# A change to a kernel

A Trainium2 kernel in Tile. Each change is traced through the code before it is run; then its result is given, and at the end why.

## The inputs

From the reference program:

~~~python
D_MODEL = 1024
BATCH = 1
SEQ = 2048
DEPTH = 1
N_META = 16
D_SSD = D_MODEL
SSD_HEAD_DIM = 64
SSD_HEADS = D_SSD // SSD_HEAD_DIM
SSD_GROUPS = 4
SSD_STATE = 128
SSD_CONV_K = 4
SSD_CHUNK = 128
SSD_CONV_DIM = D_SSD + 2 * SSD_GROUPS * SSD_STATE
GLA_HEADS = 4
GLA_DK = D_MODEL // 2
GLA_DV = D_MODEL
GLA_HEAD_K = GLA_DK // GLA_HEADS
GLA_HEAD_V = GLA_DV // GLA_HEADS
GLA_GATE_RANK = 16
GLA_GATE_TEMP = 16.0
GLA_CHUNK = 64
N_BRANCH = 2
D_BRANCH = D_MODEL
IN_WIDTHS = (
    D_SSD,
    SSD_CONV_DIM,
    SSD_HEADS,
    GLA_DK,
    GLA_DK,
    GLA_DV,
    GLA_DV,
    GLA_GATE_RANK,
    N_BRANCH * D_MODEL,
)
N_IN = sum(IN_WIDTHS)
EPS = 1e-6
kernel_name = "hybrid_ssd_gla_gated_merge"
_drawn_inputs = setup_inputs
def setup_inputs(seed: int = 0) -> dict:
    key = jax.random.key(seed)
    ks = jax.random.split(key, 16)
    f32 = jnp.float32
    nrm = jax.random.normal
    x = nrm(ks[0], (BATCH, SEQ, D_MODEL), f32)
    meta_tokens = nrm(ks[1], (N_META, D_MODEL), f32)
    norm_w = 1.0 + 0.02 * nrm(ks[2], (DEPTH, D_MODEL), f32)
    w_in = nrm(ks[3], (DEPTH, D_MODEL, N_IN), f32) * D_MODEL ** -0.5
    conv_w = nrm(ks[4], (DEPTH, SSD_CONV_K, SSD_CONV_DIM), f32) * SSD_CONV_K ** -0.5
    conv_b = 0.02 * nrm(ks[5], (DEPTH, SSD_CONV_DIM), f32)
    dt_init = jnp.exp(jax.random.uniform(ks[6], (DEPTH, SSD_HEADS), f32,
                                         minval=math.log(1e-3), maxval=math.log(1e-1)))
    dt_bias = dt_init + jnp.log(-jnp.expm1(-dt_init))
    a_log = jnp.log(jax.random.uniform(ks[7], (DEPTH, SSD_HEADS), f32, minval=1.0, maxval=16.0))
    d_skip = 1.0 + 0.1 * nrm(ks[8], (DEPTH, SSD_HEADS), f32)
    ssd_norm_w = 1.0 + 0.02 * nrm(ks[9], (DEPTH, D_SSD), f32)
    gla_gate_w2 = nrm(ks[10], (DEPTH, GLA_GATE_RANK, GLA_DK), f32) * GLA_GATE_RANK ** -0.5
    gla_gate_b = 0.5 * nrm(ks[11], (DEPTH, GLA_DK), f32)
    gla_norm_w = 1.0 + 0.02 * nrm(ks[12], (DEPTH, GLA_HEAD_V), f32)
    w_branch = nrm(ks[13], (DEPTH, N_BRANCH, D_BRANCH, D_MODEL), f32) * D_BRANCH ** -0.5
    w_out = nrm(ks[14], (DEPTH, D_MODEL, D_MODEL), f32) * D_MODEL ** -0.5
    final_norm_w = 1.0 + 0.02 * nrm(ks[15], (D_MODEL,), f32)
    return {"x": x, "meta_tokens": meta_tokens, "norm_w": norm_w, "w_in": w_in,
            "conv_w": conv_w, "conv_b": conv_b, "dt_bias": dt_bias, "a_log": a_log,
            "d_skip": d_skip, "ssd_norm_w": ssd_norm_w, "gla_gate_w2": gla_gate_w2,
            "gla_gate_b": gla_gate_b, "gla_norm_w": gla_norm_w, "w_branch": w_branch,
            "w_out": w_out, "final_norm_w": final_norm_w}
def setup_inputs(seed=0):
    import zlib
    import numpy as np
    out = dict(_drawn_inputs(seed))
    spreads = {}
    factors = {'norm_w': 3.013,
     'conv_b': 19.448,
     'ssd_norm_w': 200.0,
     'gla_norm_w': 106.192,
     'final_norm_w': 23.433,
     'd_skip': 62.073}
    for name, (base, spread) in spreads.items():
        noise = np.random.default_rng([zlib.crc32(name.encode()), seed]).standard_normal(out[name].shape)
        drawn = base * np.exp(spread * noise) if base else spread * noise
        out[name] = __import__('jax').numpy.asarray(drawn.astype(out[name].dtype))
    for name, factor in factors.items():
        out[name] = (out[name] * factor).astype(out[name].dtype)
    return out
~~~

## The kernel

This version passes the check below. Parts that the changes do not touch are left out, as marked.

~~~python
from contextlib import ExitStack
import concourse.bass as bass
import concourse.tile as tile
from concourse import mybir
from concourse._compat import with_exitstack
F32 = mybir.dt.float32
F32R = mybir.dt.float32r
BF16 = mybir.dt.bfloat16
U8 = mybir.dt.uint8
AF = mybir.ActivationFunctionType
ALU = mybir.AluOpType
P = 128
D = 1024
KT = 8
META = 16
BLK = 512
NCH = BLK // P
SG = 4
GH = 4
NH = 16
EPS = 1e-6
NWR = 3
NSQ = 5
NT4 = 5
NACT = 8
NC1 = 6
LEVELS = (64, 32, 16, 8, 4, 2)
NMSK = len(LEVELS) + 1
QSCALE = 128.0 ** -0.5
ITEMP = 1.0 / 16.0
T_SSD = 0
T_GLA = 16
T_GATE = 32
@with_exitstack
def trunk_kernel(ctx: ExitStack, tc: tile.TileContext, xm, xmt, w_feat, w_tok, w_zm, w_br, w_o,
                 cf32, cmsk, pvec, fnw, hvec, gw2, out):
    nc = tc.nc
    seq = xm.shape[0] - META
    nblk = seq // BLK
    cnt = [0]
    def mk(pool, shape, dt, tag, **kw):
        cnt[0] += 1
        return pool.tile(shape, dt, tag=tag, name=f"{tag}_{cnt[0]}", **kw)
    base = ctx.enter_context(tc.tile_pool(name="base", bufs=1))
    wdram = ctx.enter_context(tc.tile_pool(name="wdram", bufs=1, space=bass.MemoryType.DRAM))
    dpool = ctx.enter_context(tc.tile_pool(name="dpool", bufs=2, space=bass.MemoryType.DRAM))
    mhalf = base.tile([P, 4], F32, name="mhalf")
    nc.vector.memset(mhalf, -0.5)
    def left(name):
        return wdram.tile([P, BLK], F32, tag=name, name=name, bufs=1)
    u_left = [[left(f"u_{b}_{kt}") for kt in range(KT)] for b in range(nblk)]
    y_left = [[[left(f"y{n}_{b}_{kt}") for kt in range(KT)] for b in range(nblk)] for n in range(2)]
    HB = BLK // 2
    UNIT = 2 * BLK
    nsb = seq // UNIT
    def make_sums(pool, tag, nb, braw, sums, j, c, store):
        cs = slice(c * HB, (c + 1) * HB)
        pair = [mk(pool, [P, 512], F32, tag, bufs=nb).rearrange("p (i c) -> p i c", i=2) for _ in range(2)]
        for r, (k, t) in zip((t[:, i] for t in pair for i in range(2)), ((0, 1), (0, 0), (1, 1), (1, 0))):
            nc.sync.dma_start(r, braw(4 * k + j, t)[:, cs])
        yield
        (b12, b11), (b22, b21) = [(t[:, 0], t[:, 1]) for t in pair]
        for o, x, y in ((b11, b12, b11), (b12, b22, b12), (b22, b22, b11), (b21, b21, b22)):
            nc.gpsimd.tensor_tensor(o, x, y, op=ALU.subtract)
        yield
        for dst, src in zip(sums, pair):
            store.dma_start(dst[j][:, :, cs], src)
    def new_sums(name):
        return [[wdram.tile([P, 2, BLK], F32, tag=f"{name}_t{i}_{j}", name=f"{name}_t{i}_{j}", bufs=1)
                 for j in range(4)] for i in range(2)]
    def braw_u(s):
        return lambda k, t: u_left[2 * s + t][k]
    def braw_y(n, s):
        return lambda k, t: y_left[n][2 * s + t][k]
    def braw_o(k, t):
        return w_o[t, :, k * BLK:(k + 1) * BLK]
# ... lines 77 to 90 left out
    upool = inputs.enter_context(tc.tile_pool(name="upool", bufs=2))
    wpool = inputs.enter_context(tc.tile_pool(name="wpool", bufs=3))
    first = ctx.enter_context(ExitStack())
    def pool1(name, bufs):
        return first.enter_context(tc.tile_pool(name=name, bufs=bufs, side="right"))
    bpool, wk, sm, const = pool1("bpool", 1), pool1("wk", 2), pool1("sm", 4), pool1("const", 1)
    pj = ctx.enter_context(tc.tile_pool(name="pj", bufs=3, space=bass.MemoryType.PSUM))
    pt = ctx.enter_context(tc.tile_pool(name="pt", bufs=3, space=bass.MemoryType.PSUM))
    pc = ctx.enter_context(tc.tile_pool(name="pc", bufs=2, space=bass.MemoryType.PSUM))
    def bank(pool, tag):
        return mk(pool, [P, 512], F32, tag)
    cst = const.tile([P, 4, P], F32, name="cst")
# ... lines 103 to 105 left out
    pv = const.tile([P, 118], F32, name="pv")
# ... lines 107 to 113 left out
    ones_r = const.tile([P, P], F32R, name="ones_r")
# ... lines 115 to 118 left out
    s_ssd = const.tile([P, SG, 256], F32, name="s_ssd")
    s_gla = const.tile([P, GH, 256], F32, name="s_gla")
    tails = const.tile([P, 16, 3], F32, name="tails")
    nc.vector.memset(tails, 0.0)
    kept, unsaved = {}, []
    def load_w(key, src):
        n = src.shape[-1]
        hl = mk(wpool, [P, 2, 512], F32R, "whl", bufs=4)[:, :, :n]
        if key in kept:
            nc.sync.dma_start(hl.bitcast(F32), kept[key])
        else:
            save(2)
            raw = raws.pop(key) if key in raws else load_raw(src)
            nc.scalar.activation(hl[:, 0], raw, AF.Copy)
            nc.gpsimd.tensor_tensor(hl[:, 1], raw, hl[:, 0].bitcast(F32), op=ALU.subtract)
            kept[key] = wdram.tile([P, 2, n], F32, tag="k_" + key, name="k_" + key, bufs=1)
            unsaved.append((kept[key], hl.bitcast(F32)))
        return hl[:, 0], hl[:, 1]
    raws = {}
    def load_raw(src):
        raw = mk(wpool, [P, 512], F32, "wr", bufs=NWR)[:, :src.shape[-1]]
        nc.sync.dma_start(raw, src)
        return raw
    def save(n):
        while len(unsaved) > n:
            nc.sync.dma_start(*unsaved.pop(0))
    def accum(ps, stat, mov, first, last, **kw):
        (sh, sl), (mh, ml) = stat, mov
        nc.tensor.matmul(ps, sh, mh, start=first, stop=False, **kw)
        nc.tensor.matmul(ps, sh, ml, start=False, stop=False, **kw)
        nc.tensor.matmul(ps, sl, mh, start=False, stop=last, **kw)
    def proj_feat(key, src, segs, moving):
        pss = [bank(pj, "pj") for _ in segs]
        for half in range(2):
            h, lo = load_w(f"{key}_{half}", src[:, half * 512:(half + 1) * 512])
            for k4 in range(4):
                kt = half * 4 + k4
                cs = slice(k4 * P, (k4 + 1) * P)
                for ps, (a, n) in zip(pss, segs):
                    accum(ps[:, :n], (h[:, cs], lo[:, cs]), moving(kt, a, n), kt == 0, kt == KT - 1)
        return pss
    def proj_tok(key, src, u, starts, banks, width=256, per=2, sub=None):
        nq = KT // per
        opened = set()
        for q0 in range(0, nq, 2):
            if q0 == nq // 2:
                yield
            ws = [load_w(f"{key}_{q}", src[:, q * per * width:(q + 1) * per * width]) for q in (q0, q0 + 1)]
            for i, ((bk, ps), a) in enumerate(zip(banks, starts)):
                c0 = sub if sub is not None and i >= NCH else 0
                for k2 in range(2 * per):
                    kt = q0 * per + k2
                    h, lo = ws[k2 // per]
                    cs = slice(k2 % per * width + c0, (k2 % per + 1) * width)
                    accum(ps[:, c0:width], tuple(t[:, kt, a:a + P] for t in u),
                          (h[:, cs], lo[:, cs]), bk not in opened, kt == KT - 1, skip_group_check=True)
                    opened.add(bk)
    def halves_of(pool, tag):
        bks = [bank(pool, tag) for _ in range(2)]
        return bks, [(i // 2, bks[i // 2][:, i % 2 * 256:(i % 2 + 1) * 256]) for i in range(4)]
    def rstd_of(ssq, n, scale):
        r = mk(sm, [P, 4], F32, "rstd")
        nc.vector.tensor_scalar(r[:, :n], ssq, scale, EPS, op0=ALU.mult, op1=ALU.add)
        nc.gpsimd.tensor_tensor(r[:, :n], r[:, :n], mhalf[:, :n], op=ALU.pow)
        return r
    def split(h, lo, src):
        nc.scalar.activation(h, src, AF.Copy)
        nc.vector.tensor_tensor(lo, src, h.bitcast(F32), op=ALU.subtract)
    def load_u(b):
        m0 = META if b == 0 else 0
        row0 = META - m0 + b * BLK
        tt = m0 + BLK
        pair = mk(upool, [P, 2, KT * (META + BLK)], F32R, "u")[:, :, :KT * tt]
        uh, ul = [pair[:, i].rearrange("p (k t) -> p k t", k=KT) for i in range(2)]
        def rows_rstd(r0, n, vector=False):
            ss = mk(sm, [P, 1], F32, "ss")
            if m0:
                xt = mk(wk, [P, D], F32, "tok4", bufs=NT4)
                nc.sync.dma_start(xt[:n], xm[r0:r0 + n, :])
                if vector:
                    nc.vector.scalar_tensor_tensor(xt[:n], xt[:n], 1.0, xt[:n], op0=ALU.mult, op1=ALU.mult,
                                                   accum_out=ss[:n])
                else:
                    nc.scalar.activation(xt[:n], xt[:n], AF.Square, accum_out=ss[:n])
            else:
                s2 = mk(sm, [P, 2], F32, "ss2")
                for i in range(2):
                    xt = mk(wk, [P, META + BLK], F32, "acc")[:, :BLK]
                    nc.sync.dma_start(xt, xm[r0:r0 + n, i * BLK:(i + 1) * BLK])
                    nc.scalar.activation(xt, xt, AF.Square, accum_out=s2[:, i:i + 1])
                nc.vector.tensor_tensor(ss, s2[:, 0:1], s2[:, 1:2], op=ALU.add)
# ... lines 210 to 214 left out
        if m0:
            rm_s = rows_rstd(0, META, True)
        for c in range(NCH):
            rs.append(rows_rstd(META + b * BLK + c * P, P, c % 2))
# ... lines 219 to 251 left out
    def fetch_u(b):
        next_u[b] = yield from load_u(b)
    for _ in fetch_u(0):
        pass
    nc.sync.dma_start(cst[:, 2:], cf32[:, 2:])
    hv = const.tile([P, 2, NH], F32, name="hv")
    nc.sync.dma_start(hv, hvec)
    hcw = const.tile([P, 16, 4], F32, name="hcw")
    nc.vector.tensor_scalar(hcw, conv_w, 0.5, None, op0=ALU.mult)
    hcb = const.tile([P, 16], F32, name="hcb")
    nc.vector.tensor_scalar(hcb, conv_b, 0.5, None, op0=ALU.mult)
    hsw = const.tile([P, 8], F32, name="hsw")
    nc.vector.tensor_scalar(hsw, ssd_w, 0.5, None, op0=ALU.mult)
    hgw = const.tile([P, 2], F32, name="hgw")
    nc.vector.tensor_scalar(hgw, gla_w, 0.5, None, op0=ALU.mult)
    nega = const.tile([P, NH], F32, name="nega")
    nc.scalar.activation(nega, hv[:, 1], AF.Exp)
    nc.vector.tensor_scalar(nega, nega, -1.0, None, op0=ALU.mult)
    w2 = const.tile([48, 512], F32R, name="w2")
    msk = const.tile([P, NMSK, P], U8, name="msk")
    def late_constants():
        w2r = mk(wk, [P, META + BLK], F32, "act", bufs=NACT)[:48, :512]
        for i in range(3):
            nc.sync.dma_start(w2r[16 * i:16 * i + 16, :], gw2)
        nc.scalar.activation(w2, w2r, AF.Copy)
        nc.vector.tensor_tensor(w2[32:48], w2r[32:48], w2[32:48].bitcast(F32), op=ALU.subtract)
        mstg = mk(wk, [P, D], F32, "tok4", bufs=NT4)[:, :NMSK * P]
        nc.sync.dma_start(mstg, cmsk)
        nc.vector.tensor_copy(msk.rearrange("p l t -> p (l t)"), mstg)
    class Block:
        pass
    def new_block(b, u):
        o = Block()
        o.b, o.u = b, u
        o.m0 = META if b == 0 else 0
        o.tt = o.m0 + BLK
        o.segs_all = [(0, o.tt // 2), (o.tt // 2, o.tt // 2)] if b == 0 else [(0, BLK)]
        o.segs_real = [(o.m0, BLK)]
        o.starts = [o.m0 + c * P for c in range(NCH)]
        o.chunks = ([(0, META)] if o.m0 else []) + [(a, P) for a in o.starts]
        o.ci0 = 1 if o.m0 else 0
        o.nck = len(o.chunks)
        for nm in ("tkd", "tkc", "wde", "ecu", "dec"):
            setattr(o, nm, mk(bpool, [P, 5, NH], F32, nm, bufs=2))
        o.cumd = mk(dpool, [NH, BLK], F32, "cumd")
        o.g_all = mk(bpool, [P, GH, META + BLK], F32, "g_all")
        o.alr = mk(bpool, [P, 5, 48], F32, "alr")
        o.mov = lambda kt, a, n: tuple(t[:, kt, a:a + n] for t in u)
        return o
    def dt_chain(o, psd):
        m0, nck, ci0 = o.m0, o.nck, o.ci0
        tkd, tkc, wde, ecu, dec = o.tkd, o.tkc, o.wde, o.ecu, o.dec
        def t80(tag):
            return mk(sm, [P, 5, NH], F32, tag, bufs=1)[:, :nck]
        x = t80("dx")
        for i in range(nck):
            nc.vector.tensor_tensor(x[:, i], psd[i][:, 256:272], hv[:, 0], op=ALU.add)
            nc.scalar.activation(
                o.alr[:, i].rearrange("p (r c) -> p r c", c=16),
                psd[i][:, 272:288].unsqueeze(1).to_broadcast([P, 3, 16]), AF.Copy)
        e = t80("de")
        nc.scalar.activation(e, x, AF.Abs)
        nc.scalar.activation(e, e, AF.Exp, scale=-1.0)
        w1 = t80("dw")
        nc.vector.tensor_scalar(w1, e, 1.0, None, op0=ALU.add)
        ln = t80("dl")
        nc.scalar.activation(ln, w1, AF.Ln)
        nc.vector.scalar_tensor_tensor(e, w1, 1.0, e, op0=ALU.subtract, op1=ALU.subtract)
        nc.vector.tensor_tensor(ln, ln, e, op=ALU.subtract)
        dt = tkd[:, :nck]
        nc.vector.scalar_tensor_tensor(dt, x, 0.0, ln, op0=ALU.max, op1=ALU.add)
        nc.vector.tensor_tensor(x, dt, nega.unsqueeze(1).to_broadcast([P, nck, NH]), op=ALU.mult)
        yield
        ps = bank(pt, "pt")
        nc.tensor.matmul(ps[:, :nck * NH], tri, x.rearrange("p c h -> p (c h)"), start=True, stop=True)
        nc.vector.tensor_copy(tkc[:, :nck].rearrange("p c h -> p (c h)"), ps[:, :nck * NH])
        ps = bank(pt, "pt")
        if m0:
            nc.tensor.matmul(ps[:, :NH], ones[:META], x[:META, 0], start=True, stop=True)
        nc.tensor.matmul(ps[:, ci0 * NH:nck * NH], ones, x[:, ci0:].rearrange("p c h -> p (c h)"),
                         start=True, stop=True)
        psv = ps[:, :nck * NH].rearrange("p (c h) -> p c h", h=NH)
        nc.scalar.activation(dec[:, :nck], psv, AF.Exp)
        nc.vector.tensor_tensor(wde[:, :nck], psv, tkc[:, :nck], op=ALU.subtract)
        nc.vector.tensor_scalar(wde[:, :nck], wde[:, :nck], 0.0, None, op0=ALU.min)
        nc.scalar.activation(wde[:, :nck], wde[:, :nck], AF.Exp)
        nc.vector.tensor_tensor(wde[:, :nck], wde[:, :nck], dt, op=ALU.mult)
        nc.scalar.activation(ecu[:, :nck], tkc[:, :nck], AF.Exp)
        yield
        ps = bank(pt, "pt")
        for c in range(NCH):
            nc.tensor.transpose(ps[:NH, c * P:(c + 1) * P], tkc[:, ci0 + c], ident)
        cr = mk(wk, [P, 3 + META + BLK], F32, "cin")[:NH, :BLK]
        nc.scalar.activation(cr, ps[:NH], AF.Copy)
        nc.scalar.dma_start(o.cumd, cr)
    def gates(o):
        m0, tt, chunks, g_all = o.m0, o.tt, o.chunks, o.g_all
        ast = mk(wk, [P, META + BLK], F32R, "act", bufs=NACT)[:48, :tt]
        for a, n in ([(0, META), (m0, BLK)] if m0 else [(0, BLK)]):
            ps = bank(pt, "pt")
            for i, (ca, cn) in enumerate(chunks):
                if a <= ca < a + n:
                    nc.tensor.transpose(ps[:48, ca - a:ca - a + cn], o.alr[:cn, i], ident[:cn, :cn])
            nc.scalar.activation(ast[:, a:a + n], ps[:48, :n], AF.Copy)
            nc.vector.tensor_tensor(ast[:32, a:a + n], ps[:32, :n], ast[:32, a:a + n].bitcast(F32),
                                    op=ALU.subtract)
            nc.scalar.activation(ast[:16, a:a + n], ps[:16, :n], AF.Copy)
        yield
        for h2 in range(0, GH, 2):
            gmt = mk(wk, [P, 2, META + BLK], F32, "tok4", bufs=NT4)
            for h in (h2, h2 + 1):
                gm = gmt[:, h % 2, :tt]
                gb = gate_b[:, h:h + 1]
                for i, (a, n) in enumerate(o.segs_all):
                    ps = bank(*((pt, "pt") if i else (pj, "pj")))
                    nc.tensor.matmul(ps[:, :n], w2[:, h * P:(h + 1) * P], ast[:, a:a + n],
                                     start=True, stop=True)
                    nc.vector.tensor_scalar(gm[:, a:a + n], ps[:, :n], gb, 0.0, op0=ALU.add, op1=ALU.min)
                    nc.scalar.activation(g_all[:, h, a:a + n], ps[:, :n], AF.Abs, bias=gb)
            ga = g_all[:, h2:h2 + 2, :tt]
            nc.scalar.activation(ga, ga, AF.Exp, scale=-1.0)
            nc.scalar.activation(ga, ga, AF.Ln, bias=1.0)
            yield
            for h in (h2, h2 + 1):
                nc.vector.tensor_tensor(gmt[:, h % 2, :tt], gmt[:, h % 2, :tt], g_all[:, h, :tt], op=ALU.subtract)
                for a, n in chunks:
                    nc.vector.tensor_tensor_scan(g_all[:, h, a:a + n], ones[:, :n], gmt[:, h % 2, a:a + n], 0.0,
                                                 op0=ALU.mult, op1=ALU.add)
                yield
    def ssd_proj(o, g):
        m0, tt = o.m0, o.tt
        feats = []
        zs = mk(wk, [P, NCH, 256], F32, "tok4", bufs=NT4)
        if g == 0:
            pss = [bank(*pl) for pl in [(pj, "pj")] * 3 + [(pt, "pt")] + ([(pc, "pc")] if m0 else [])]
            yield from proj_tok("zm", w_zm, o.u, o.starts + [0] * o.ci0, list(enumerate(pss)), 288, 1, 256)
            begin(dt_chain(o, pss[NCH:] + pss[:NCH]))
            done = [(ps[:, :256], zs[:, c]) for c, ps in enumerate(pss[:NCH])]
        else:
            pss, places = halves_of(pj, "pj")
            yield from proj_tok(f"z{g}", w_tok[g], o.u, o.starts, places)
            done = [(ps, zs[:, 2 * r:2 * r + 2].rearrange("p c f -> p (c f)")) for r, ps in enumerate(pss)]
        for ps, dst in done:
            nc.scalar.activation(dst, ps, AF.Tanh, scale=0.5)
            nc.vector.scalar_tensor_tensor(dst, dst, 1.0, ps, op0=ALU.add, op1=ALU.mult)
        yield
        for j in range(4):
            ti = g * 4 + j
            pss = proj_feat(f"s{ti}", w_feat[T_SSD + ti], o.segs_all, o.mov)
            cin = mk(wk, [P, 3 + META + BLK], F32, "cin")
            acc = mk(wk, [P, META + BLK], F32, "acc")[:, :tt]
            nc.scalar.activation(cin[:, 0:3], tails[:, ti, :], AF.Copy)
            for ps, (a, n) in zip(pss, o.segs_all):
                nc.scalar.activation(cin[:, 3 + a:3 + a + n], ps[:, :n], AF.Copy)
                nc.scalar.activation(acc[:, a:a + n], ps[:, :n], AF.Identity, scale=hcw[:, ti, 3:4],
                                     bias=hcb[:, ti:ti + 1])
            nc.gpsimd.tensor_copy(tails[:, ti, :], cin[:, tt:tt + 3])
            for k in range(3):
                nc.vector.scalar_tensor_tensor(acc, cin[:, k:k + tt], hcw[:, ti, k:k + 1], acc,
                                               op0=ALU.mult, op1=ALU.add)
            f = mk(wk, [P, META + BLK], F32, "act", bufs=NACT)
            nc.scalar.activation(f[:, :tt], acc, AF.Tanh)
            nc.vector.scalar_tensor_tensor(f[:, :tt], f[:, :tt], 1.0, acc, op0=ALU.add, op1=ALU.mult)
            feats.append(f)
            yield
        begin(ssd_scan(o, g, feats, zs))
    cbs = {}
    def fetch_cb(o, g, c):
        cbs[g, c] = cb = mk(wk, [P, 4, P], F32, "cb", bufs=3)
        nc.scalar.dma_start(cb, o.cumd[4 * g:4 * g + 4, c * P:(c + 1) * P].unsqueeze(0).to_broadcast([P, 4, P]))
    def ssd_scan(o, g, feats, zs):
        m0, ci0 = o.m0, o.ci0
        tkd, tkc, wde, ecu, dec = o.tkd, o.tkc, o.wde, o.ecu, o.dec
        x0, x1, bf, cf = feats
        fetch_cb(o, g, 0)
        yield
        hs = slice(4 * g, 4 * g + 4)
        def hb(t, n):
            return t.unsqueeze(2).to_broadcast([n, 4, 64])
        if m0:
            ps = bank(pt, "pt")
            for j, f in enumerate((x0, x1, bf)):
                nc.tensor.transpose(ps[:META, j * P:(j + 1) * P], f[:, :META], ident)
            xw = mk(wk, [P, 4, 64], F32, "c1", bufs=NC1)
# ... lines 436 to 439 left out
        def meta_state():
            ps = bank(pc, "pc")
            nc.tensor.matmul(ps[:, :256], btm[:META], xw[:META].rearrange("p a c -> p (a c)"),
                             start=True, stop=True)
            nc.vector.tensor_copy(s_ssd[:, g], ps[:, :256])
# ... lines 445 to 453 left out
        held = {}
# ... lines 455 to 479 left out
        def after(c):
# ... lines 481 to 484 left out
            for h in range(4):
                nc.tensor.matmul(py[:, h * 64:(h + 1) * 64], dm[:, h], xdt[:, h], start=True, stop=True)
            nc.tensor.matmul(py[:, 256:512], cf[:, a:a + P], s_ssd[:, g], start=True, stop=True)
            pst = bank(pc, "pc")
            nc.tensor.matmul(pst[:, :256], bt, xw.rearrange("p a c -> p (a c)"), start=True, stop=True)
            sv = s_ssd[:, g].rearrange("p (h c) -> p h c", c=64)
            nc.gpsimd.tensor_tensor(sv, sv, hb(dec[:, ci, hs], P), op=ALU.mult)
            nc.vector.tensor_tensor(s_ssd[:, g], s_ssd[:, g], pst[:, :256], op=ALU.add)
            yo = mk(wk, [P, 4, 64], F32, "c1", bufs=NC1)
            nc.vector.tensor_tensor(yo, py[:, 256:512].rearrange("p (h c) -> p h c", c=64),
                                    hb(ecu[:, ci, hs], P), op=ALU.mult)
            yof = yo.rearrange("p a c -> p (a c)")
            nc.vector.tensor_tensor(yof, yof, py[:, 0:256], op=ALU.add)
            nc.vector.tensor_tensor(yof, yof, yt[:, c], op=ALU.add)
            nc.vector.tensor_tensor(yt[:, c], yof, zs[:, c], op=ALU.mult)
            jk = mk(wk, [P, 256], BF16, "junk", bufs=1)
            nc.scalar.activation(jk, yt[:, c], AF.Square, accum_out=ssq[:, c:c + 1])
# ... lines 502 to 511 left out
        yield
        r = rstd_of(ssq, 4, 1.0 / 1024)
        for c in range(NCH):
            nc.scalar.activation(yt[:, c], yt[:, c], AF.Identity, scale=r[:, c:c + 1])
        yield
        for j in range(2):
            ps = bank(pt, "pt")
            for c in range(NCH):
                nc.tensor.transpose(ps[:, c * P:(c + 1) * P], yt[:, c, j * P:(j + 1) * P], ident)
            yo = mk(wk, [P, BLK], F32, "gg", bufs=4)
            nc.scalar.activation(yo, ps, AF.Identity, scale=hsw[:, 2 * g + j:2 * g + j + 1])
            nc.scalar.dma_start(y_left[0][o.b][2 * g + j], yo)
    def gla_proj(o, h):
        m0 = o.m0
        t0 = T_GLA + 4 * h
        qs = mk(wk, [P, META + BLK], F32, "act", bufs=NACT)
        ps, = proj_feat(f"g{t0}", w_feat[t0], o.segs_real, o.mov)
        nc.scalar.activation(qs[:, :BLK], ps, AF.Copy, scale=QSCALE)
        yield
        kf = mk(wk, [P, META + BLK], F32, "act", bufs=NACT)
        for ps, (a, n) in zip(proj_feat(f"g{t0 + 1}", w_feat[t0 + 1], o.segs_all, o.mov), o.segs_all):
            nc.scalar.activation(kf[:, a:a + n], ps[:, :n], AF.Copy)
        yield
        vh = mk(wk, [P, NCH, 256], F32R, "tok4", bufs=NT4)
        vl = mk(wk, [P, NCH, 256], F32R, "tok4", bufs=NT4)
        vm = None
        pss, places = halves_of(pj, "pj")
        if m0:
            vm = mk(wk, [P, 256], F32, "c1", bufs=NC1)[:META]
            pv5 = bank(pt, "pt")
            places.append((2, pv5[:, :256]))
        yield from proj_tok(f"v{h}", w_tok[SG + h], o.u, o.starts + [0] * o.ci0, places)
        last, gs = (o.b, h) == (nblk - 1, GH - 1), []
        if last:
            begin(gla_scan(o, h, qs, kf, (vh, vl), vm, gs, True))
        if m0:
            nc.scalar.activation(vm, pv5[:META, :256], AF.Copy)
        for r, ps in enumerate(pss):
            split(*[t[:, 2 * r:2 * r + 2].rearrange("p c f -> p (c f)") for t in (vh, vl)], ps)
        yield
        for j in range(2):
            ps, = proj_feat(f"g{t0 + 2 + j}", w_feat[t0 + 2 + j], o.segs_real, o.mov)
            gg = mk(wk, [P, BLK], F32, "gg", bufs=4)
            nc.scalar.activation(gg, ps, AF.Tanh, scale=0.5)
            nc.vector.scalar_tensor_tensor(gg, gg, 1.0, ps, op0=ALU.add, op1=ALU.mult)
            gs.append(gg)
            yield
        if not last:
            begin(gla_scan(o, h, qs, kf, (vh, vl), vm, gs))
    def gla_scan(o, h, qs, kf, vt, vm, gs, last=False):
        m0, tt = o.m0, o.tt
        gf = o.g_all[:, h, :tt]
        gr = gf[:, m0:]
        q = qs[:, :BLK]
        k = kf[:, m0:tt]
        grc = gr.rearrange("p (c t) -> p c t", t=P)
        kd = mk(wk, [P, META + BLK], F32, "act", bufs=NACT)
        gl = mk(sm, [P, NCH + 1], F32, "gl")
        nc.scalar.activation(gl[:, :NCH], grc[:, :, P - 1], AF.Copy, scale=ITEMP)
        if m0:
            nc.scalar.activation(gl[:, NCH:], gf[:, META - 1:META], AF.Copy, scale=ITEMP)
            nc.scalar.activation(kd[:, :META], gf[:, :META], AF.Exp, scale=-ITEMP, bias=gl[:, NCH:])
        for c in range(NCH):
            cs = slice(m0 + c * P, m0 + (c + 1) * P)
            nc.scalar.activation(kd[:, cs], gf[:, cs], AF.Exp, scale=-ITEMP, bias=gl[:, c:c + 1])
        nc.vector.tensor_tensor(kd[:, :tt], kd[:, :tt], kf[:, :tt], op=ALU.mult)
        egl = mk(sm, [P, NCH], F32, "egl")
        nc.scalar.activation(egl, gl[:, :NCH], AF.Exp)
        qg = mk(wk, [P, META + BLK], F32, "act", bufs=NACT)[:, :BLK]
        nc.scalar.activation(qg, gr, AF.Exp, scale=ITEMP)
        nc.vector.tensor_tensor(qg, qg, q, op=ALU.mult)
        xa = mk(wk, [P, 2, P], F32, "c1", bufs=NC1)
        kqs = {}
        def level_in(half):
            nb = BLK // (2 * half)
            npc = P // (2 * half)
            def view(t):
                return t.rearrange("p (b two h) -> p b two h", two=2, h=half)
            def view5(t):
                return t.rearrange("p (r o b two h) -> p r o b two h", o=2, b=npc, two=2, h=half)
# ... lines 592 to 604 left out
        def level_out(half):
            kq = kqs.pop(half)
            ps = bank(pc, "pc")
            for r in range(2):
                nc.tensor.matmul(ps[:, r * P:(r + 1) * P], kq[:, 2 * r * P:(2 * r + 1) * P],
                                 kq[:, (2 * r + 1) * P:(2 * r + 2) * P], start=True, stop=True)
            pv2 = ps[:, :256].rearrange("p (r t) -> p r t", t=P)
            if half == 64:
                nc.scalar.activation(xa, pv2, AF.Copy)
            else:
                mi = msk[:, LEVELS.index(half)].unsqueeze(1).to_broadcast([P, 2, P])
                nc.vector.copy_predicated(xa, mi, pv2)
# ... lines 617 to 624 left out
        def turn_keys():
            ps = bank(pt, "pt")
            for c in range(NCH):
                nc.tensor.transpose(ps[:, c * P:(c + 1) * P], kd[:, m0 + c * P:m0 + (c + 1) * P], ident)
            kdt.extend(mk(wk, [P, NCH, P], F32R, "kdt", bufs=2) for _ in range(2))
            split(*[t.rearrange("p c t -> p (c t)") for t in kdt], ps)
# ... lines 631 to 648 left out
        def halves(t):
            return t.rearrange("p (r o b two) -> p r o b two", o=2, b=P // 2, two=2)
# ... lines 651 to 687 left out
        ps = bank(pt, "pt")
# ... lines 689 to 711 left out
        for j in range(2):
            ps = bank(pt, "pt")
            for c in range(NCH):
                nc.tensor.transpose(ps[:, c * P:(c + 1) * P], ot[:, c, j * P:(j + 1) * P], ident)
            nc.vector.scalar_tensor_tensor(gs[j], ps, hgw[:, j:j + 1], gs[j], op0=ALU.mult, op1=ALU.mult)
        yield
        for j in range(2):
            nc.scalar.dma_start(y_left[1][o.b][2 * h + j], gs[j])
    running, begun = [], []
    def begin(gen):
        begun.append(gen)
    def step():
        running.extend(begun)
        begun.clear()
        for gen in list(running):
            if next(gen, running) is running:
                running.remove(gen)
    def beside_unit(key):
        for j in range(4):
            for c in range(2):
                yield from make_sums(wpool, "wr", NWR, *sums[key], j, c, nc.scalar)
                yield
    ordered = ExitStack()
    ordered.enter_context(tc.manual_schedule(engines={mybir.EngineType.PE, mybir.EngineType.SP}))
    for b in range(nblk):
        o = new_block(b, next_u[b])
        for i in range(SG + GH):
            if (b, i) in beside:
                begin(beside_unit(beside[b, i]))
            if i == 1:
                begin(gates(o))
            if i == SG and b + 1 < nblk:
                begin(fetch_u(b + 1))
            for n, _ in enumerate(ssd_proj(o, i) if i < SG else gla_proj(o, i - SG)):
                step()
                if (b, i, n) == (0, 0, 1):
                    late_constants()
        save(0)
    inputs.close()
    def pool2(name, bufs, **kw):
        return ctx.enter_context(tc.tile_pool(name=name, bufs=bufs, reuse_waits="tile", **kw))
    bpl = {p: pool2(f"bops{p}", 4) for p in (1, 2)}
    rpl = pool2("raws", 1)
    apl = pool2("aops", 6)
    bt_raws = {"early": (rpl, "br0", 2)}
    g_left = [[left(f"g_{b}_{i}") for i in range(16)] for b in range(nblk)]
    p_left = [[left(f"p_{b}_{d}") for d in range(KT)] for b in range(nblk)]
    m_left = [[wdram.tile([P, 4, BLK], F32, tag=f"m_{b}_{j}", name=f"m_{b}_{j}", bufs=1) for j in range(2)]
              for b in range(nblk)]
    class Stage:
        def __init__(self, name, key, npairs, araw, fetch, use):
            self.name, self.npairs, self.araw, self.fetch, self.use = name, npairs, araw, fetch, use
            self.braw, self.sums = sums[key]
            self.b, self.braws, self.a, self.araws, self.ps, self.snap = {}, {}, {}, {}, {}, {}
        def load_b(self, p, j):
            src = {1: lambda j: self.braw(j, 0), 2: lambda j: self.braw(4 + j, 0), 3: lambda j: self.braw(4 + j, 1),
                   4: lambda j: self.sums[1][j][:, 1], 5: lambda j: self.sums[0][j][:, 1],
                   6: lambda j: self.sums[1][j][:, 0], 7: lambda j: self.sums[0][j][:, 0]}[p]
            pool, tag, nb = bt_raws.get("all") or bt_raws["early"]
            raw = self.braws[p, j] = mk(pool, [P, BLK], F32, tag, bufs=nb)
            nc.sync.dma_start(raw, src(j))
        def prep_b(self, p, j):
            raw = self.braws[p, j]
            t = mk(bpl[p], [P, 2, BLK], F32R, f"b{p}")
            nc.scalar.activation(t[:, 0], raw, AF.Copy)
            nc.vector.tensor_tensor(t[:, 1], raw, t[:, 0].bitcast(F32), op=ALU.subtract)
            self.b[p, j] = t
        def load_a(self, n):
            def raw(i, j):
                t = mk(rpl, [P, 4, P], F32, "ar", bufs=8)
                nc.sync.dma_start(t, self.araw(n, i, j))
                return t
            self.araws[n] = [raw(0, 0), raw(1, 0), raw(1, 1), raw(0, 1)]
            self.a[n] = {1: self.araws[n][0], 2: self.araws[n][3]}
        def sum_a(self, n):
            a11, a21, a22, a12 = self.araws.pop(n)
            s1, s2, s4 = [mk(rpl, [P, 4, P], F32, "as", bufs=6) for _ in range(3)]
            nc.gpsimd.tensor_tensor(s1, a21, a22, op=ALU.add)
            nc.gpsimd.tensor_tensor(s2, s1, a11, op=ALU.subtract)
            nc.gpsimd.tensor_tensor(a21, a11, a21, op=ALU.subtract)
            nc.gpsimd.tensor_tensor(s4, a12, s2, op=ALU.subtract)
            self.a[n].update({3: s4, 4: a22, 5: s1, 6: s2, 7: a21})
        def prep_a(self, n, p):
            src = self.a[n][p]
            t = mk(apl, [P, 2, 4, P], F32R, "a")
            nc.scalar.activation(t[:, 0], src, AF.Copy)
            nc.vector.tensor_tensor(t[:, 1], src, t[:, 0].bitcast(F32), op=ALU.subtract)
            self.a[n][p] = t
# ... lines 800 to 817 left out
    DONE = {2: (0, 0), 5: (1, 1), 4: (1, 0), 3: (0, 1)}
    stores = []
    def store(dst, src):
        stores.append((dst, src))
    def io():
        return mk(opl, [P, BLK], F32, "io", bufs=8)
    def total(ps, snap):
        if snap is None:
            return ps
        nc.vector.tensor_tensor(snap, snap, ps, op=ALU.add)
        return snap
    def gate_stage(s):
        def use(n, i, t, ps, snap):
            x = total(ps, snap)
            th = io() if snap is None else snap
            nc.scalar.activation(th, x, AF.Tanh, scale=0.5)
            store(g_left[2 * s + t][2 * n + i], th)
        return Stage(f"gate{s}", ("g", s), 8,
                     lambda n, i, j: w_feat[T_GATE + 2 * n + i, :, j * BLK:(j + 1) * BLK].rearrange(
                         "p (k c) -> p k c", c=P), lambda n, i, t: None, use)
    def branch_stage(s, nb):
        got = {}
        def fetch(n, i, t):
            d, b = 2 * n + i, 2 * s + t
            th = io()
            nc.sync.dma_start(th, g_left[b][nb * 8 + d])
            part = None
            if nb:
                part = io()
                nc.sync.dma_start(part, p_left[b][d])
            got[n, i, t] = th, part
        def use(n, i, t, ps, snap):
            d, b = 2 * n + i, 2 * s + t
            th, part = got.pop((n, i, t))
            x = total(ps, snap)
            nc.vector.scalar_tensor_tensor(th, th, 1.0, x, op0=ALU.add, op1=ALU.mult)
            if nb == 0:
                store(p_left[b][d], th)
            else:
                nc.vector.tensor_tensor(part, part, th, op=ALU.add)
                store(m_left[b][d // 4][:, d % 4], part)
# ... lines 859 to 863 left out
        def fetch(n, i, t):
            r0 = (2 * n + i) * P
            r = res[n, i, t] = io()
            nc.sync.dma_start(r, xm[META + r0:META + r0 + P, t * BLK:(t + 1) * BLK])
            if t and len(fns) < 2:
                for hf in range(2):
                    fns.append(mk(opl, [P, BLK], F32, "br", bufs=5))
                    nc.sync.dma_start(fns[hf], fnw[:, hf * BLK:(hf + 1) * BLK].to_broadcast([P, BLK]))
# ... lines 872 to 897 left out
    PS = (1, 2, 6, 7, 5, 3, 4)
# ... lines 899 to 904 left out
    NEARLY = 4
    order[:NEARLY] = [(stages[0], n, p) for n in range(2) for p in (1, 2)]
    AHEAD, LOAD = 5, 9
    todo = {}
    def at(pos, fn):
        pos = max(pos, -1)
        todo.setdefault(int(pos // 1), []).append((pos, fn))
    def load_sum_a(st, n):
        st.load_a(n)
        st.sum_a(n)
# ... lines 915 to 928 left out
    for key, st in zip(late, (stages[0], stages[-4])):
        i, end = begins[stages.index(st)] + 9, begins[stages.index(st) + 1] - 16
        for j in range(4):
            for c in range(2):
                def begin_sums(key=key, j=j, c=c, pos=i + (end - i) * (2 * j + c) / 8):
                    def gen():
                        yield from make_sums(opl, "io", 8, *sums[key], j, c, nc.scalar)
                    g = gen()
                    for k in range(3):
                        at(pos + 2 * k, lambda: next(g, None))
                begin_sums()
    def run(i):
        for _, fn in sorted(todo.get(i, []), key=lambda e: e[0]):
            fn()
    def flush(due):
        for dst, src in due:
            nc.scalar.dma_start(dst, src)
    st = stages[0]
    def b_ops(p, js):
        for j in js:
            st.load_b(p, j)
            st.prep_b(p, j)
# ... lines 951 to 968 left out
    first.close()
    bpl.update({p: pool2(f"bops{p}", 4, side="right") for p in (6, 7, 5, 3, 4)})
    opl, spl = pool2("outs", 1, side="right"), pool2("small", 4, side="right")
    bt_raws["all"] = opl, "br", 5
    with tc.manual_schedule(engines={mybir.EngineType.SP}):
        run(-1)
        for i, (st, n, p) in enumerate(order):
            if i >= 2:
                due, stores[:] = stores[:], []
# ... lines 978 to 982 left out
def _layout(inputs):
    import numpy as np
    x = np.asarray(inputs["x"])[0]
    xm = np.concatenate([np.asarray(inputs["meta_tokens"]), x], axis=0)
    w_in = np.asarray(inputs["w_in"])[0]
    f = w_in.dtype
    def tiles(w, width):
        n = w.shape[1] // width
        t = w.reshape(KT, P, n, width).transpose(2, 1, 0, 3)
        return np.ascontiguousarray(t.reshape(n, P, KT * width))
    o_z, o_xs, o_b, o_c, o_dt = 0, 1024, 2048, 2560, 3072
    o_q, o_k, o_v, o_g, o_a, o_m = 3088, 3600, 4112, 5136, 6160, 6176
    def cols(o, n):
        return w_in[:, o:o + n]
    feat = []
    for g in range(SG):
        feat += [cols(o_xs + g * 256, 256), cols(o_b + g * P, P), cols(o_c + g * P, P)]
    for h in range(GH):
        feat += [cols(o_q + h * P, P), cols(o_k + h * P, P), cols(o_g + h * 256, 256)]
    feat += [cols(o_m, 2048)]
    w_zm = tiles(np.concatenate([cols(o_z, 256), cols(o_dt, 16), cols(o_a, 16)], axis=1), 288)[0]
    w_feat = tiles(np.concatenate(feat, axis=1), P)
    w_tok = tiles(np.concatenate([cols(o_z, 1024), cols(o_v, 1024)], axis=1), 256)
    wb = np.asarray(inputs["w_branch"])[0]
    w_br = np.concatenate([tiles(wb[0], P), tiles(wb[1], P)], axis=0)
    w_o = tiles(np.asarray(inputs["w_out"])[0], 512)
    idx = np.arange(P)
    cf32 = np.zeros((P, 4, P), f)
    cf32[:, 0] = np.eye(P)
    cf32[:, 1] = idx[None, :] >= idx[:, None]
    row, col = idx[:, None], idx[None, :]
    cf32[:, 2] = col > row
    cf32[:, 3] = col < row
    cmsk = np.zeros((P, NMSK, P), f)
    cmsk[:, 0] = np.eye(P)
    for i, h in enumerate(LEVELS + (1,)):
        if i:
            cmsk[:, i] = (row // (2 * h) == col // (2 * h)) & (row // h != col // h)
    def pcol(v):
        return v.reshape(-1, P).T
    cw = np.asarray(inputs["conv_w"])[0]
    cb = np.asarray(inputs["conv_b"])[0]
    order = []
    for g in range(SG):
        order += [2 * g, 2 * g + 1, 8 + g, 12 + g]
    cw_t = cw.reshape(4, 16, P)[:, order].transpose(2, 1, 0).reshape(P, 64)
    cb_t = cb.reshape(16, P)[order].T
    d_skip = np.broadcast_to(np.asarray(inputs["d_skip"])[0][None], (P, NH))
    pvec = np.concatenate([pcol(np.asarray(inputs["norm_w"])[0]), cw_t, cb_t,
                           pcol(np.asarray(inputs["ssd_norm_w"])[0]), pcol(np.asarray(inputs["gla_norm_w"])[0]),
                           pcol(np.asarray(inputs["gla_gate_b"])[0]), d_skip], axis=1)
    hvec = np.stack([np.asarray(inputs["dt_bias"])[0], np.asarray(inputs["a_log"])[0]])
    hvec = np.broadcast_to(hvec[None], (P, 2, NH))
    xmt = np.ascontiguousarray(xm.T.reshape(KT, P, -1).transpose(1, 0, 2))
    return {"xm": xm, "xmt": xmt, "w_feat": w_feat, "w_tok": w_tok, "w_zm": w_zm, "w_br": w_br, "w_o": w_o, "cf32": cf32, "cmsk": cmsk.reshape(P, -1),
            "pvec": pvec, "fnw": np.asarray(inputs["final_norm_w"])[None], "hvec": hvec,
            "gw2": np.asarray(inputs["gla_gate_w2"])[0]}
def kernel(**inputs):
    import numpy as _np
    import concourse.bacc as _bacc
    from concourse.bass_utils import run_bass_kernel_spmd as _run
    nc = _bacc.Bacc("TRN2", target_bir_lowering=False, num_devices=1)
    arrays, args = {}, []
    for name, a in _layout(inputs).items():
        a = _np.ascontiguousarray(a)
        arrays[f"in_{name}"] = a
        args.append(nc.dram_tensor(f"in_{name}", a.shape, mybir.dt.from_np(a.dtype), kind="ExternalInput").ap())
    shape = inputs["x"].shape
    args.append(nc.dram_tensor("out_h", shape[1:], F32, kind="ExternalOutput").ap())
    with tile.TileContext(nc, schedule_with_timeline_sim=True) as tc:
        trunk_kernel(tc, *args)
    r = _run(nc, [arrays], core_ids=[0])
    return r.results[0]["out_h"].reshape(shape)
~~~

## The check

Each version is built for the chip and then run in the instruction-level simulator with its race detector on. The run must end, and the outputs must be finite and agree with the reference within bounds. A version can fail by a data race, a semaphore race, a deadlock, NaN or inf, wrong values, a read of memory that it has not written, or a refusal by the build. The simulator fills memory that was never written with NaN and refuses most reads of bytes that still belong to an earlier tile. Tile gives a tile its slot at its first write; tiles of one tag take their slots in the order in which the code first writes them, while other ready work may be reordered; a deadlock over slots is found when the kernel is built.

## Change 1, to the kernel above

~~~diff
--- before.py
+++ after.py
@@ -21,7 +21,7 @@
 EPS = 1e-6
 NWR = 3
 NSQ = 5
-NT4 = 5
+NT4 = 6
 NACT = 8
 NC1 = 6
 LEVELS = (64, 32, 16, 8, 4, 2)
@@ -32,7 +32,7 @@
 T_GLA = 16
 T_GATE = 32
 @with_exitstack
-def trunk_kernel(ctx: ExitStack, tc: tile.TileContext, xm, xmt, w_feat, w_tok, w_zm, w_br, w_o,
+def trunk_kernel(ctx: ExitStack, tc: tile.TileContext, xm, xmt, w_feat, w_pair, w_z3, w_zm, w_br, w_o,
                  cf32, cmsk, pvec, fnw, hvec, gw2, out):
     nc = tc.nc
     seq = xm.shape[0] - META
@@ -161,7 +161,7 @@
         nq = KT // per
         opened = set()
         for q0 in range(0, nq, 2):
-            if q0 == nq // 2:
+            if q0 and (q0 == nq // 2 or width == 512):
                 yield
             ws = [load_w(f"{key}_{q}", src[:, q * per * width:(q + 1) * per * width]) for q in (q0, q0 + 1)]
             for i, ((bk, ps), a) in enumerate(zip(banks, starts)):
@@ -176,6 +176,8 @@
     def halves_of(pool, tag):
         bks = [bank(pool, tag) for _ in range(2)]
         return bks, [(i // 2, bks[i // 2][:, i % 2 * 256:(i % 2 + 1) * 256]) for i in range(4)]
+    def token_banks(m0):
+        return [bank(*pl) for pl in [(pj, "pj")] * 3 + [(pt, "pt")] + ([(pc, "pc")] if m0 else [])]
     def rstd_of(ssq, n, scale):
         r = mk(sm, [P, 4], F32, "rstd")
         nc.vector.tensor_scalar(r[:, :n], ssq, scale, EPS, op0=ALU.mult, op1=ALU.add)
@@ -292,10 +294,11 @@
         o.ci0 = 1 if o.m0 else 0
         o.nck = len(o.chunks)
         for nm in ("tkd", "tkc", "wde", "ecu", "dec"):
-            setattr(o, nm, mk(bpool, [P, 5, NH], F32, nm, bufs=2))
+            setattr(o, nm, mk(bpool, [P, 5, NH], F32, nm))
         o.cumd = mk(dpool, [NH, BLK], F32, "cumd")
         o.g_all = mk(bpool, [P, GH, META + BLK], F32, "g_all")
         o.alr = mk(bpool, [P, 5, 48], F32, "alr")
+        o.gla, o.vals, o.gs = {}, {}, {}
         o.mov = lambda kt, a, n: tuple(t[:, kt, a:a + n] for t in u)
         return o
     def dt_chain(o, psd):
@@ -309,12 +312,12 @@
             nc.scalar.activation(
                 o.alr[:, i].rearrange("p (r c) -> p r c", c=16),
                 psd[i][:, 272:288].unsqueeze(1).to_broadcast([P, 3, 16]), AF.Copy)
-        e = t80("de")
+        e = wde[:, :nck]
         nc.scalar.activation(e, x, AF.Abs)
         nc.scalar.activation(e, e, AF.Exp, scale=-1.0)
-        w1 = t80("dw")
+        w1 = tkc[:, :nck]
         nc.vector.tensor_scalar(w1, e, 1.0, None, op0=ALU.add)
-        ln = t80("dl")
+        ln = dec[:, :nck]
         nc.scalar.activation(ln, w1, AF.Ln)
         nc.vector.scalar_tensor_tensor(e, w1, 1.0, e, op0=ALU.subtract, op1=ALU.subtract)
         nc.vector.tensor_tensor(ln, ln, e, op=ALU.subtract)
@@ -381,20 +384,30 @@
     def ssd_proj(o, g):
         m0, tt = o.m0, o.tt
         feats = []
-        zs = mk(wk, [P, NCH, 256], F32, "tok4", bufs=NT4)
         if g == 0:
-            pss = [bank(*pl) for pl in [(pj, "pj")] * 3 + [(pt, "pt")] + ([(pc, "pc")] if m0 else [])]
+            pss = token_banks(m0)
             yield from proj_tok("zm", w_zm, o.u, o.starts + [0] * o.ci0, list(enumerate(pss)), 288, 1, 256)
             begin(dt_chain(o, pss[NCH:] + pss[:NCH]))
-            done = [(ps[:, :256], zs[:, c]) for c, ps in enumerate(pss[:NCH])]
+            o.zs = {0: mk(wk, [P, NCH, 256], F32, "tok4", bufs=NT4)}
+            done = [(ps[:, :256], o.zs[0][:, c]) for c, ps in enumerate(pss[:NCH])]
+        elif g == 1:
+            pss = token_banks(0)
+            yield from proj_tok("z1", w_pair[0], o.u, o.starts, list(enumerate(pss)), 512, 1)
+            o.zs.update({i: mk(wk, [P, NCH, 256], F32, "tok4", bufs=NT4) for i in (1, 2)})
+            done = [(ps[:, i * 256:(i + 1) * 256], o.zs[1 + i][:, c]) for c, ps in enumerate(pss) for i in range(2)]
+        elif g == 3:
+            pss, places = halves_of(pj, "pj")
+            yield from proj_tok("z3", w_z3, o.u, o.starts, places)
+            zs = o.zs[3] = mk(wk, [P, NCH, 256], F32, "tok4", bufs=NT4)
+            done = [(ps, zs[:, 2 * r:2 * r + 2].rearrange("p c f -> p (c f)")) for r, ps in enumerate(pss)]
         else:
-            pss, places = halves_of(pj, "pj")
-            yield from proj_tok(f"z{g}", w_tok[g], o.u, o.starts, places)
-            done = [(ps, zs[:, 2 * r:2 * r + 2].rearrange("p c f -> p (c f)")) for r, ps in enumerate(pss)]
+            done = []
+        zs = o.zs[g]
         for ps, dst in done:
             nc.scalar.activation(dst, ps, AF.Tanh, scale=0.5)
             nc.vector.scalar_tensor_tensor(dst, dst, 1.0, ps, op0=ALU.add, op1=ALU.mult)
-        yield
+        if done:
+            yield
         for j in range(4):
             ti = g * 4 + j
             pss = proj_feat(f"s{ti}", w_feat[T_SSD + ti], o.segs_all, o.mov)
@@ -521,8 +534,7 @@
             yo = mk(wk, [P, BLK], F32, "gg", bufs=4)
             nc.scalar.activation(yo, ps, AF.Identity, scale=hsw[:, 2 * g + j:2 * g + j + 1])
             nc.scalar.dma_start(y_left[0][o.b][2 * g + j], yo)
-    def gla_proj(o, h):
-        m0 = o.m0
+    def gla_keys(o, h):
         t0 = T_GLA + 4 * h
         qs = mk(wk, [P, META + BLK], F32, "act", bufs=NACT)
         ps, = proj_feat(f"g{t0}", w_feat[t0], o.segs_real, o.mov)
@@ -531,24 +543,24 @@
         kf = mk(wk, [P, META + BLK], F32, "act", bufs=NACT)
         for ps, (a, n) in zip(proj_feat(f"g{t0 + 1}", w_feat[t0 + 1], o.segs_all, o.mov), o.segs_all):
             nc.scalar.activation(kf[:, a:a + n], ps[:, :n], AF.Copy)
-        yield
-        vh = mk(wk, [P, NCH, 256], F32R, "tok4", bufs=NT4)
-        vl = mk(wk, [P, NCH, 256], F32R, "tok4", bufs=NT4)
-        vm = None
-        pss, places = halves_of(pj, "pj")
-        if m0:
-            vm = mk(wk, [P, 256], F32, "c1", bufs=NC1)[:META]
-            pv5 = bank(pt, "pt")
-            places.append((2, pv5[:, :256]))
-        yield from proj_tok(f"v{h}", w_tok[SG + h], o.u, o.starts + [0] * o.ci0, places)
-        last, gs = (o.b, h) == (nblk - 1, GH - 1), []
-        if last:
-            begin(gla_scan(o, h, qs, kf, (vh, vl), vm, gs, True))
-        if m0:
-            nc.scalar.activation(vm, pv5[:META, :256], AF.Copy)
-        for r, ps in enumerate(pss):
-            split(*[t[:, 2 * r:2 * r + 2].rearrange("p c f -> p (c f)") for t in (vh, vl)], ps)
-        yield
+        o.gla[h] = [qs, kf]
+        yield
+    def gla_values(o, h):
+        m0 = o.m0
+        vs = [[mk(wk, [P, NCH, 256], F32R, "tok4", bufs=NT4) for _ in range(2)] for _ in range(2)]
+        vms = [s_gla[:META, h + i] for i in range(2)]
+        pss = token_banks(m0)
+        yield from proj_tok(f"v{h}", w_pair[1 + h // 2], o.u, o.starts + [0] * o.ci0, list(enumerate(pss)), 512, 1)
+        for c, ps in enumerate(pss[:NCH]):
+            for (vh, vl), i in zip(vs, range(2)):
+                split(vh[:, c], vl[:, c], ps[:, i * 256:(i + 1) * 256])
+        for i in range(2):
+            if m0:
+                nc.scalar.activation(vms[i], pss[NCH][:META, i * 256:(i + 1) * 256], AF.Copy)
+            o.vals[h + i] = vs[i], vms[i]
+        yield
+    def gla_out_gates(o, h, gs):
+        t0 = T_GLA + 4 * h
         for j in range(2):
             ps, = proj_feat(f"g{t0 + 2 + j}", w_feat[t0 + 2 + j], o.segs_real, o.mov)
             gg = mk(wk, [P, BLK], F32, "gg", bufs=4)
@@ -556,8 +568,20 @@
             nc.vector.scalar_tensor_tensor(gg, gg, 1.0, ps, op0=ALU.add, op1=ALU.mult)
             gs.append(gg)
             yield
-        if not last:
-            begin(gla_scan(o, h, qs, kf, (vh, vl), vm, gs))
+    def gla_proj(o, h):
+        end = o.b == nblk - 1 and h >= GH - 2
+        gs = o.gs.setdefault(h, [])
+        if not end or h == GH - 2:
+            yield from gla_keys(o, h)
+        if h % 2 == 0:
+            yield from gla_values(o, h)
+        if end and h == GH - 2:
+            begin(gla_scan(o, h, *o.gla[h], *o.vals[h], gs))
+            yield from gla_keys(o, h + 1)
+            begin(gla_scan(o, h + 1, *o.gla[h + 1], *o.vals[h + 1], o.gs.setdefault(h + 1, []), True))
+        yield from gla_out_gates(o, h, o.gs[h])
+        if not end:
+            begin(gla_scan(o, h, *o.gla[h], *o.vals[h], gs, h % 2 == 1))
     def gla_scan(o, h, qs, kf, vt, vm, gs, last=False):
         m0, tt = o.m0, o.tt
         gf = o.g_all[:, h, :tt]
@@ -1002,7 +1026,8 @@
     feat += [cols(o_m, 2048)]
     w_zm = tiles(np.concatenate([cols(o_z, 256), cols(o_dt, 16), cols(o_a, 16)], axis=1), 288)[0]
     w_feat = tiles(np.concatenate(feat, axis=1), P)
-    w_tok = tiles(np.concatenate([cols(o_z, 1024), cols(o_v, 1024)], axis=1), 256)
+    w_pair = tiles(np.concatenate([cols(o_z + 256, 512), cols(o_v, 1024)], axis=1), 512)
+    w_z3 = tiles(cols(o_z + 768, 256), 256)[0]
     wb = np.asarray(inputs["w_branch"])[0]
     w_br = np.concatenate([tiles(wb[0], P), tiles(wb[1], P)], axis=0)
     w_o = tiles(np.asarray(inputs["w_out"])[0], 512)
@@ -1034,7 +1059,7 @@
     hvec = np.stack([np.asarray(inputs["dt_bias"])[0], np.asarray(inputs["a_log"])[0]])
     hvec = np.broadcast_to(hvec[None], (P, 2, NH))
     xmt = np.ascontiguousarray(xm.T.reshape(KT, P, -1).transpose(1, 0, 2))
-    return {"xm": xm, "xmt": xmt, "w_feat": w_feat, "w_tok": w_tok, "w_zm": w_zm, "w_br": w_br, "w_o": w_o, "cf32": cf32, "cmsk": cmsk.reshape(P, -1),
+    return {"xm": xm, "xmt": xmt, "w_feat": w_feat, "w_pair": w_pair, "w_z3": w_z3, "w_zm": w_zm, "w_br": w_br, "w_o": w_o, "cf32": cf32, "cmsk": cmsk.reshape(P, -1),
             "pvec": pvec, "fnw": np.asarray(inputs["final_norm_w"])[None], "hvec": hvec,
             "gw2": np.asarray(inputs["gla_gate_w2"])[0]}
 def kernel(**inputs):
~~~

### Trace

1. Hunks in order.
 - `NT4` 5 to 6: one more "tok4" slot.
 - Signature: `w_tok` becomes `w_pair` and `w_z3`.
 - `proj_tok`: at width 512 it yields at every `q0` except 0.
 - `token_banks`: three "pj" banks, one "pt", and one "pc" for the meta rows.
 - `new_block`: tkd, tkc, wde, ecu and dec drop to one buffer; new dicts `gla`, `vals`, `gs`.
 - `dt_chain`: `e`, `w1`, `ln` live in wde, tkc, dec.
 - `ssd_proj`: group 1 projects z for groups 1 and 2 at width 512; group 2 has no z projection and one yield fewer; group 3 uses `w_z3`.
 - `gla_proj` is divided into keys, values (per pair of heads) and gates; the meta values go to `s_gla[:META, h + i]`.
 - `_layout`: new weight arrays.

2. Layout and keys. `w_pair` is `tiles` of 1536 columns at width 512, so shape (3, 128, 4096): index 0 is z columns 256..767, index 1 is v columns 0..511, index 2 is v columns 512..1023. `w_pair[1 + h // 2]` gives 1 for h=0 and 2 for h=2. `w_z3` is (128, 2048), z columns 768..1023. The returned dict order `w_feat, w_pair, w_z3, w_zm` matches the signature. With per=1 and width=512 each `load_w` slice has 512 columns, the size of "whl". The keys z1_0..7, z3_0..3, v0_0..7 and v2_0..7 do not collide.

3. Matmul widths. `accum(ps[:, c0:width], ...)` with c0=0 and width=512 writes 512 fp32, one full 2 KiB bank, which the Trainium skill's PSUM page gives as the limit for one matmul output. Each bank has one group with `bk not in opened` true on its first matmul only, so no second start clears its bits. This closes.

4. `dt_chain` aliases. Does a reused tile lose a value early? `e` in wde is last read by `ln - e`; wde is next written by `tensor_tensor(wde, psv, tkc)` later. `w1` in tkc is last read by the `scalar_tensor_tensor` that rewrites `e`; tkc is then overwritten by the `tensor_copy`. `ln` in dec is read into `dt` before `activation(dec, psv, AF.Exp)`. All shapes are `[P, nck, NH]`, and Tile orders the reuse by its dependency tracking. Closed by those lines.

5. Meta values in `s_gla`. `vms` are `[16, 256]` F32 slices written by ScalarE before the scan begins, and `o.vals[h + i]` carries them. Their consumer in the scan lies in left-out lines, so the exact write of the state after them is not judged. A matmul reading the slice and a later write of the same tile would be ordered by Tile.

6. PSUM slots during the group 1 projection. `pj` is created with `bufs=3`. `token_banks(0)` takes `[(pj, "pj")] * 3 + [(pt, "pt")]`: all three pj slots. In `proj_tok` with per=1, `nq = 8` and `q0` = 0, 2, 4, 6. At q0=0 all four banks receive their first matmul, so all three pj slots are taken. Yields come at q0=2, 4 and 6, because `width == 512`. The readers (`Tanh` with `ps`, then `scalar_tensor_tensor`) follow the last matmul, `kt == KT - 1`, at q0=6. The pj slots therefore stay held across three calls of `step()`.

7. Does anything that runs in those three steps ask for pj? For b=0, i=1 the driver executes `if i == 1: begin(gates(o))` before the loop over `ssd_proj(o, 1)`. The first `step()`, at the yield of q0=2, moves `gates` into `running` and advances it: transposes into "pt", writes of `ast`, then the first `yield`. The second `step()`, at the yield of q0=4, resumes it at `for h2 in range(0, GH, 2)`. There, for h=0 and i=0, `ps = bank(*((pt, "pt") if i else (pj, "pj")))` takes a pj tile, and `nc.tensor.matmul(ps[:, :n], w2[...], ast[...])` is its first write. `gates` is printed whole and the diff does not touch it.

8. Can that matmul get a slot? It is the fourth pj tile among three slots. Older pj tiles from group 0 come before z1 and do not help: z1's three banks already hold every slot. A slot frees only when one of z1's banks has been read. Those reads need z1's matmuls for kt=4..7, which the code emits after this `step()` returns. PE is inside `tc.manual_schedule(engines={mybir.EngineType.PE, mybir.EngineType.SP})`, so its instructions stay in the code's order: the gate matmul precedes z1's remaining matmuls. The gate matmul waits for z1's release; z1's release waits for matmuls behind the gate matmul. That is a cycle.

9. Does the old count disagree? Before the change, `halves_of(pj, "pj")` took two pj banks, leaving the third for `gates`. Width 256 with per=2 gave one yield while open, at q0=2, so only the first step of `gates` ran there, and it needs only pt. The second step came at the yield after the Tanh reads were issued. Both margins are gone.

10. Could the other engines break the cycle? Moving ScalarE or VectorE work earlier does not help: the `Tanh` of z1 depends on data from kt=7, and no other reader of those banks exists. The Trainium skill's TensorE page also says matmuls start and complete in program order. The same arrangement recurs for blocks 1 to 3, where `segs_all` has one segment, so i=0 again takes pj.

11. The remaining places, briefly. In `gla_values` the three pj banks are again held over three yields; the printed scan code takes pt and pc there, and the rest of it is left out. With meta rows one pc bank is held as well, leaving one for the SSD scan: `pst` may follow `py`, whose pool is in left-out lines. The "tok4" order among scan tiles is also partly left out. None of these comes before group 1 of block 0.

12. Space: tok4 grows by one slot of 2 x 528 x 4 = 4224 bytes; five bpool buffers of 320 bytes and three sm buffers of 320 bytes go away. The net growth is about 1.7 KB and the total cannot be formed from the printed lines.

13. Weighing. The cycle in steps 6 to 8 depends on no timing: the slot count, the yields and the PE order are fixed by the code. The forecast is a deadlock over the pj slots, found when the kernel is built, at the first gate matmul of block 0.

Verdict before the run: it deadlocks (chance of passing: 4 in 100).

### Result

The version deadlocked.

~~~text
DeadlockException: Deadlock detected!
Tile cin_204_1542 (needed by I-1544, InstActivation from kernel.py::416) is waiting for a slot of tag 'cin' of pool 'wk' (bufs=2); all of that tag's slots are held by cin_162_1289, cin_186_1423.
Tile pj_131_1061 (needed by I-1062, InstMatmult from kernel.py::370) is waiting for a slot of tag 'pj' of pool 'pj' (bufs=3); all of that tag's slots are held by pj_101_927, pj_102_928, pj_103_929.
Tile whl_158_1227 (needed by I-1231, InstActivation from kernel.py::132) is waiting for a slot of tag 'whl' of pool 'wpool' (bufs=4); all of that tag's slots are held by whl_135_1079, whl_137_1086, whl_140_1126, whl_142_1133.
Tile cb_292_2135 (needed by I-2136, InstDMACopy from kernel.py::434) is waiting for a slot of tag 'cb' of pool 'wk' (bufs=3); all of that tag's slots are held by cb_234_1758, cb_251_1855, cb_276_2034.
If the tiles on a line above must be live at the same time, raise bufs= for their tag or give some of them another tag.
  line 1077, in kernel: with tile.TileContext(nc, schedule_with_timeline_sim=True) as tc:
~~~

## Trying a fix

Steps 6 to 8 found this fault. The message's pj_131 (I-1062, line 370) is the gate matmul of step 8, and pj_101, pj_102 and pj_103 are the z1 banks of step 6. With PE order fixed, the waits for cin, whl and cb likely follow from it.

~~~diff
--- before.py
+++ after.py
@@ -367,5 +367,5 @@
                 gb = gate_b[:, h:h + 1]
                 for i, (a, n) in enumerate(o.segs_all):
-                    ps = bank(*((pt, "pt") if i else (pj, "pj")))
+                    ps = bank(pt, "pt")
                     nc.tensor.matmul(ps[:, :n], w2[:, h * P:(h + 1) * P], ast[:, a:a + n],
                                      start=True, stop=True)
~~~

The gate matmuls now rotate through the two pt slots that z1 leaves, and both readers of each bank follow from its own matmul, so z1 no longer blocks them. No other printed generator begun beside a projection takes pj. The risk is in left-out scan lines: they may hold pt or pc banks over a yield while gla_values keeps one pt and, with meta rows, one pc, and the order of the tok4 tiles or the space total may fail next. Chance of passing: 62 in 100.

The patched version passed the check.

The run confirms that the pj wait is gone and that no second fault showed; the patched version was not run on a chip. The patch cures the fault for the check and keeps the whole change. It gives up the gates' use of pj: in block 0 they took turns between pj and pt, and in blocks 1 to 3, with one segment, they took only pj. Only the first pair of heads meets z1's open banks: the second comes after their `Tanh` reads. The forecast's doubts about pt, pc and "tok4" were guesses at left-out lines.

## Why change 1 failed

The rule, from the code and the message: a matmul cannot wait for a slot whose release needs later matmuls of its own ordered queue. The earlier kernel was protected because z1 held two pj banks and yielded once while they were open, at a step where `gates` needs only pt.

On a chip. The build stops while the instructions are being ordered, so no program exists and nothing reaches a chip.

The trace in hindsight. The forecast was right. Steps 6 to 8 decided it, and step 9's account of the earlier margin recounts correctly. Step 1 is false in "one yield fewer": group 2 loses two yields, the one inside `proj_tok` and the one after the `Tanh` loop. It did not affect the cycle. Step 10 is false in "no other reader of those banks exists": the `scalar_tensor_tensor` after each `Tanh`, which step 6 names, also reads `ps`. It too needs the matmul for kt=7, so it frees no bank earlier and the cycle stands. Steps 5 and 11 leave points open because the scans are partly left out; the patched version keeps those lines, so their doubts about `s_gla`, pc and tok4 produced no failure there. Step 12's total was not formed, and the patched version built with the same tile sizes.

To carry over. When a change holds more slots of a tag, or holds them across more yields, list each generator that can be stepped at those yields. Check whether it needs more slots of that tag than are left, with its first write on an order-fixed queue ahead of the instructions that the release of the held slots needs.
